# A change to a kernel

A Trainium2 kernel in raw Bass. Each change is traced through the code before it is run; then its result is given, and at the end why.

## The inputs

From the reference program:

~~~python
D_MODEL = 1024
BATCH = 1
SEQ = 256
DEPTH = 1
CHUNK = 64
Q_BLOCK = 2 * CHUNK
HEAD_DIM = 64
CONV_CH = 256
CONV_W = 3
SB_HEADS = 6
FOX_HEADS = 6
SB_DIM = SB_HEADS * HEAD_DIM
FOX_DIM = FOX_HEADS * HEAD_DIM
D_MIX = CONV_CH + SB_DIM + FOX_DIM
D_IN = 3 * CONV_CH + 3 * SB_DIM + 3 * FOX_DIM + FOX_HEADS
N_MOD = 6
N_EXPERTS = 32
TOP_K = 4
D_EXPERT = D_MODEL
SWIGLU_ALPHA = 1.702
SWIGLU_LIMIT = 7.0
EPS = 1e-6
DEPTH_2 = 2
MIX_WIDTH = D_MODEL
A_HEADS = 4
A_HEAD_DIM = MIX_WIDTH // 2 // A_HEADS
A_WIDTH = A_HEADS * A_HEAD_DIM
B_HEADS = 4
B_HEAD_DIM = MIX_WIDTH // 2 // B_HEADS
B_WIDTH = B_HEADS * B_HEAD_DIM
IN_AB = A_WIDTH + 2 * B_WIDTH
CONV_WIDTH = 31
POOL_WINDOWS = (2, 4, 8, 16)
C_GROUPS = len(POOL_WINDOWS)
C_GROUP_DIM = D_MODEL // C_GROUPS
D_FF = int(math.ceil((8 * D_MODEL / 3) / 256) * 256)
N_EVEN = (DEPTH_2 + 1) // 2
N_ODD = DEPTH_2 // 2
RMS_EPS = 1e-6
LN_EPS = 1e-5
_drawn_inputs = setup_inputs
def setup_inputs(seed=0):
    out = dict(first_inputs(seed))
    for name, value in second_inputs(seed + 1).items():
        if name != "x":
            out[name + "_2"] = value
    return out
def setup_inputs(seed=0):
    import zlib
    import numpy as np
    out = dict(_drawn_inputs(seed))
    spreads = {}
    factors = {'sb_q_g': 5.083,
     'sb_k_g': 5.719,
     'fox_q_g': 5.285,
     'fox_k_g': 4.293,
     'router_b': 2.956,
     'b_mlp1': 23.988,
     'b_mlp2': 30.008,
     'conv_b_2': 4.16,
     'conv_ln_b_2': 7.661}
    for name, (base, spread) in spreads.items():
        noise = np.random.default_rng([zlib.crc32(name.encode()), seed]).standard_normal(out[name].shape)
        drawn = base * np.exp(spread * noise) if base else spread * noise
        out[name] = __import__('jax').numpy.asarray(drawn.astype(out[name].dtype))
    for name, factor in factors.items():
        out[name] = (out[name] * factor).astype(out[name].dtype)
    return out
~~~

## The kernel

This version passes the check below. Parts that the changes do not touch are left out, as marked.

~~~python
from contextlib import ExitStack
import numpy as np
import concourse.bass as bass
from concourse import mybir
F32 = mybir.dt.float32
F32R = mybir.dt.float32r
I32 = mybir.dt.int32
ALU = mybir.AluOpType
ACT = mybir.ActivationFunctionType
AX = mybir.AxisListType.X
NRING = 16
SCRATCH = 4096
UNIT = 2048
NEXP = 32
CAP = 64
MORE = 32
LIMIT = CAP + MORE
NFF = 22
BIG = 1.0e30
C_IE, C_T1, C_T2, C_MS, C_CM, C_ONE, C_IOTA, C_END = 0, 384, 512, 640, 768, 1152, 1280, 1408
ROWS = ["norm1_g", "norm2_g", "out_norm_g", "mix0", "mix1", "ffn0", "ffn1"]
RID = {n: i for i, n in enumerate(ROWS)}
GAIN = {"mix0": "mix0", "ffn0": "ffn0", "ffn1": "ffn1"}
CB, CC, CU, SQ, SK, SV, FQ, FK, FV, FL = 0, 256, 512, 768, 1152, 1536, 1920, 2304, 2688, 3072
IN_COLS = [SQ, SK, FV, FQ, FK, SV]
IN_WIDE = [384, 384, 390, 384, 384, 384, 384, 384]
IN_BANKS = [(0, 1), (4, 5), (2, 6), (0, 1), (2, 0), (1, 2), (0, 1), (2, 0)]
PIECES = [(b, kp) for kps in ((0, 1), (2, 3)) for b in range(3) for kp in kps]
PIECES += [(b, kp) for b in range(3, 8) for kp in range(4)]
AT_PIECE = {bk: n for n, bk in enumerate(PIECES)}
HEADS = [range(4), range(4, 6)]
# ... lines 32 to 37 stand in the diff
Y_PARTS = {"sb": (2, 3), "fox": (4, 5, 6, 7), "conv": (0, 1)}
def constants():
    p = np.arange(128)[:, None]
    c = np.arange(128)[None, :]
    t = np.zeros((128, C_END), np.float32)
    t[:, C_IE:C_IE + 384] = (np.arange(384)[None, :] == p + 128)
    t[:, C_T1:C_T1 + 128] = (p <= c)
    t[:, C_T2:C_T2 + 128] = (p > c)
    t[:, C_MS:C_MS + 128] = (p < c)
    causal = np.where(c <= p, 0.0, -BIG)
    t[:, C_CM:C_CM + 128] = causal
    t[:, C_CM + 256:C_CM + 384] = causal
    t[:, C_ONE:C_ONE + 128] = 1.0
    t[:, C_IOTA:C_IOTA + 128] = c % CAP + 1
    return t
def dft_tables():
    def cs(n, scale):
        k = (np.arange(n)[:, None] * np.arange(n)[None, :]) % n
        a = 2.0 * np.pi * k / n
        return np.cos(a) * scale, np.sin(a) * scale
    c2, s2 = cs(256, 1.0 / 16.0)
    c1, s1 = cs(128, 128.0 ** -0.5)
    out = np.zeros((128, 896), np.float32)
# ... lines 61 to 71 left out
        lo = np.clip(pos - w // 2, 0, 256)
        hi = np.clip(pos - w // 2 + w, 0, 256)
# ... lines 74 to 83 left out
    def tick(self, name=None):
        self.n += 1
        if name is not None:
            self.counts[name] = (self.key, self.n)
        return self.sem, 1
# ... lines 89 to 93 left out
LOADS = ["c", "const", "const2", "cumr", "x", "rows", "ab", "fb", "rb", "cw", "cwr", "vr", "gq", "rw", "ab2", "b1", "b2", "ps", "final", "out", "again", "w1_6", "w1_7"]
# ... lines 95 to 111 left out
def ring_order():
# ... lines 113 to 123 left out
    order += [("abc", c) for c in AB] + [("abr", kk) for kk in range(2)] + [("dft",), ("fm",)]
# ... lines 125 to 130 left out
    units, uses, prior, at = {}, [0] * NRING, [None] * NRING, 0
# ... lines 132 to 143 left out
        before = [prior[s]]
        prior[s] = name
# ... lines 146 to 153 left out
def build(nc, I, out, counts, counting):
    with ExitStack() as ctx:
# ... lines 156 to 159 left out
        ring = ctx.enter_context(nc.sbuf_tensor("ring", [128, NRING * UNIT], F32))
# ... lines 161 to 166 left out
        sig = {f"{e}_{s}": Signal(f"{e}_{s}", sem(f"s_{e}_{s}"), counts)
# ... lines 168 to 173 left out
        def done(name):
            if counting and name not in counts:
                return sig["pe_ada"].sem, 1
            key, n = counts[name]
            return sig[key].sem, n
# ... lines 179 to 182 left out
        def landed(name):
            if name in (("w1", 0, 6), ("w1", 0, 7)):
                return s_load[f"w1_{name[2]}"], 16
            s, n, _ = units[held(name)[0]]
# ... lines 187 to 273 left out
        lf, lg, cum = (sm(12).rearrange("p (t h) -> p t h", t=2) for _ in range(3))
# ... lines 275 to 344 left out
        LIN, GLU, SIG = [v1(o_mr, 512), v1(o_mr + 512, 512)], v1(o_mr + 1024, 512), v1(o_qk + 2048, 512)
# ... lines 346 to 421 left out
        def piece(st, n):
            if st == "in":
                name, bufs = ("in", PIECES[n][0], PIECES[n][1] // 2), in_bufs
            elif st == "out":
                name, bufs = ("out", OUT_K[n] // 2), out_bufs
            elif st == "ab":
                name, bufs = ("abc", AB[n // 2]) if n < 8 else ("abr", n // 2 - 4), ab_bufs
            else:
                l = int(st[-1])
                name = (("gate", "up")[n % 4 // 2], l, n // 4) if n < 2 * NFF else ("down", l, (n - 2 * NFF) // 2)
                bufs = ffn_bufs
            hi, lo = bufs[n % len(bufs)]
            m = OUT_K[n] % 2 if st == "out" else n % 2
            if name[0] == "in":
                c = 2 * IN_WIDE[name[1]]
                src = unit(name)[:, c * m:c * m + c].rearrange("p (k n) -> p k n", k=2)
                hi, lo = (w[:, 0:c].rearrange("p (k n) -> p k n", k=2) for w in (hi, lo))
            elif name[0] in ("abc", "gate", "up"):
                src = rows_of(name, 8)[:, :, m * 128:(m + 1) * 128]
                hi, lo = (w.rearrange("p (k n) -> p k n", k=8) for w in (hi, lo))
            elif name[0] == "abr":
                src = rows_of(name, 4)[:, 2 * m:2 * m + 2, :]
                hi, lo = (w.rearrange("p (k n) -> p k n", k=2) for w in (hi, lo))
            else:
                src = rows_of(name, 2)[:, m, :]
            return src, hi, lo, name, len(bufs)
        def emptied(name):
            kind = name[0]
            if kind in ("in", "out", "abc", "abr", "gate", "up", "down"):
                st, n = {
                    "in": lambda: ("in", AT_PIECE[name[1], 2 * name[2] + 1]),
                    "out": lambda: ("out", 2 * OUT_KK.index(name[1]) + 1),
                    "abc": lambda: ("ab", 2 * AB.index(name[1]) + 1),
                    "abr": lambda: ("ab", 9 + 2 * name[1]),
                    "gate": lambda: (f"ffn{name[1]}", 4 * name[2] + 1),
                    "up": lambda: (f"ffn{name[1]}", 4 * name[2] + 3),
                    "down": lambda: (f"ffn{name[1]}", 2 * NFF + 2 * name[2] + 1),
                }[kind]()
                return [(st, "lo", n)]
            if kind == "w1":
                return [("w1", name[1], name[2] + wide(name)), ("w1b", name[1], (0, 1, 2, 2)[name[2] // 2])]
            if kind == "w2":
                return [("w2", name[1], name[2] + wide(name)), ("w2b", name[1])]
            if kind == "dft":
                return [("width", 3)]
            if kind == "outab" and name[1] == 2:
                return [("outab", 3)]
            return [name]
        def mm3(pe, o, lh, ll, rh, rl, first, last):
            pe.matmul(o, lh, rh, start=first, stop=False)
            pe.matmul(o, lh, rl, start=False, stop=False)
            return pe.matmul(o, ll, rh, start=False, stop=last)
        def skip(e, s, n0):
# ... lines 475 to 479 left out
        def _(pe):
# ... lines 481 to 488 left out
            def turn(src, m, bank, name):
                for k in (2 * m, 2 * m + 1):
                    for i in range(2):
                        o = (k % 2) * 256 + i * 128
                        t = pe.transpose(PS[:, bank, o:o + 128], src(i, k), ident)
# ... lines 494 to 507 left out
            def mod_turned(h):
                b, v = MODS[h]
                o = 3 * h, 16 - 16 * h
                pe.wait_ge(*done(f"mod {'AB'[h]}"))
# ... lines 512 to 514 left out
                t.then_inc(*P.tick(f"mod {'AB'[h]} turned"))
# ... lines 516 to 542 left out
            def project(*pieces):
                for n in pieces:
                    b, kp = PIECES[n]
                    w = IN_WIDE[b]
                    _, hi, lo, _, _ = piece("in", n)
# ... lines 548 to 749 left out
            def out_tile(n, i, ns):
                _, hi, lo, _, _ = piece("out", n)
                k = OUT_K[n]
                c = slice(512 * ns, 512 * ns + 512)
# ... lines 754 to 1046 left out
            def expert(e, here):
# ... lines 1048 to 1050 left out
                for m in range(2, 8):
# ... lines 1052 to 1087 left out
                    if more and m == 5:
# ... lines 1089 to 1095 left out
                        then = pe.value_load(cnt[0:1, e + 1:e + 2], min_val=0, max_val=256)
                    if more and m == 6:
                        if b < 7 and e:
                            pe.wait_ge(*done(("xgt", b + 1, q)))
                        second_gather(e + 1, then > CAP)
# ... lines 1101 to 1107 left out
                if more:
# ... lines 1109 to 1115 left out
                    second_start(e + 1, then > CAP)
# ... lines 1117 to 1149 left out
                return then if more else None
# ... lines 1151 to 1168 left out
            with pe.If(over > LIMIT):
                then = here
                for e in range(NEXP - 6, NEXP):
                    then = expert(e, then)
# ... lines 1173 to 1202 left out
            with pe.Else():
                for Q, n in counted:
                    Q.n = n
                then = here
                for e in range(NEXP - 6, NEXP):
                    then = expert(e, then)
# ... lines 1209 to 1230 left out
            for n in range(8):
                c = 2 * AB[n // 2] + n % 2
                _, hi, lo, _, _ = piece("ab", n)
                pe.wait_ge(*done(("ab", "lo", n)))
# ... lines 1235 to 1239 left out
                t.then_inc(*P.tick(("ab", "used", n)))
                if n == 0:
                    vectors_turned()
            for u in range(4):
                _, hi, lo, _, _ = piece("ab", 8 + u)
                pe.wait_ge(*done(("ab", "lo", 8 + u)))
# ... lines 1246 to 1250 left out
                t.then_inc(*P.tick(("ab", "used", 8 + u)))
# ... lines 1252 to 1293 left out
            def some(gen, n=1):
                for _ in range(n):
# ... lines 1296 to 1329 left out
            part = out_ab(0)
            some(part)
            spread_roots(0)
            some(part, 2)
            part = out_ab(1)
            some(part)
            centre(1)
            for i in range(2):
                for ns in range(2):
                    some_out_ab(i, ns, range(3, 4))
                    if (i, ns) == (0, 1):
                        spread_sums(1)
            pe.wait_ge(*landed(("outab", 2)))
            pe.wait_ge(*done(("yc", 0)))
            some_out_ab(0, 0, range(4, 6))
            spread_roots(1)
            some_out_ab(0, 1, range(4, 6))
            some_out_ab(1, 0, range(4, 6))
            pe.wait_ge(*landed(("outab", 3)))
            pe.wait_ge(*done(("yc", 1)))
            for ns in range(2):
                some_out_ab(0, ns, range(6, 8))
            some_out_ab(1, 0, range(6, 8))
# ... lines 1353 to 1359 stand in the diff
                    bg, bu = [(gu, gu + 1), (gu + 2, gu + 3)][j % 2]
                    for bank in (bg, bu):
                        for m in range(2):
                            n = 4 * j + 2 * (bank == bu) + m
                            _, hi, lo, _, _ = piece(st, n)
                            pe.wait_ge(*done((st, "lo", n)))
                            if bank == bg and m == 0 and j >= 2:
                                pe.wait_ge(*done((st, "gated", j - 2)))
                            for k in range(8):
                                if n == 0 and k % 2 == 0:
                                    turned_ready(st, k)
                                t = mm3(pe, PS[:, bank, m * 256:(m + 1) * 256], hi[:, k, :], lo[:, k, :], HTH[:, k, :],
                                        HTL[:, k, :], k == 0, k == 7)
                            t.then_inc(*P.tick((st, "used", n)))
                def down(k, i, ns):
                    _, hi, lo, _, _ = piece(st, 2 * NFF + k)
                    pe.wait_ge(*done((st, "lo", 2 * NFF + k)))
                    return mm3(pe, PS[:, 4 - gu + 2 * i + ns, :], FTH[:, k, i * 128:(i + 1) * 128],
                               FTL[:, k, i * 128:(i + 1) * 128], hi[:, ns * 512:(ns + 1) * 512],
                               lo[:, ns * 512:(ns + 1) * 512], k == 0, k == NFF - 1)
                for k in range(NFF - 4):
                    if k % 2 == 0:
                        pe.wait_ge(*done((st, "f", k // 2)))
                    for i, ns in LAST:
                        t = down(k, i, ns)
                    t.then_inc(*P.tick((st, "used", 2 * NFF + k)))
                pe.wait_ge(*done((st, "f", NFF // 2 - 1)))
                for ks in ((NFF - 4, NFF - 3), (NFF - 2, NFF - 1)):
                    for ns in range(2):
                        for k in ks:
                            t = down(k, 0, ns)
# ... lines 1391 to 1398 stand in the diff
            pt = unit(("pool",)).rearrange("p (g b n) -> p g b n", g=4, b=2)
# ... lines 1400 to 1406 stand in the diff
                                  pt[:, k // 2, i, c], start=i == 0 and k % 2 == 0, stop=i == 1 and k % 2 == 1)
# ... lines 1408 to 1415 stand in the diff
                for g in range(4):
                    b = 2 * i + g // 2
                    pe.wait_ge(*done(("pooled", g)))
                    for c in range(2):
                        t = pe.matmul(PS[:, b, (g % 2) * 256:(g % 2) * 256 + 256],
                                      HT[:, 2 * g + c, i * 128:(i + 1) * 128], pm[:, 2 * g + c, :],
                                      start=c == 0, stop=c == 1)
                    if g % 2:
# ... lines 1424 to 1430 stand in the diff
            def lo(st, n):
                src, h, l, _, _ = piece(st, n)
                dve.wait_ge(*done((st, "hi", n)))
                dve.tensor_tensor(l, src, h.bitcast(F32), ALU.subtract).then_inc(*V.tick((st, "lo", n)))
            def mod_done(b, bank):
                last = {"A": ("modA", 3), "B": ("modB", 3), 1: ("ada", 1, 7), 2: ("scale2", 3), 3: ("gate2", 3)}
                at = {"A": 0, "B": 2, 1: 1, 2: 2, 3: 0}[b]
                dve.wait_ge(*done(last[b]))
                dve.tensor_tensor(modr[:, at, :], PS[:, bank, :], modr[:, at, :], ALU.add).then_inc(*V.tick(f"mod {b}"))
            def a1s1(h):
                v, ks = MODS[h][1], slice(4 * h, 4 * h + 4)
                dve.wait_ge(*done(f"mod {'AB'[h]} turned"))
                dve.scalar_tensor_tensor(out=a1[:, ks], in0=v[:, 1, :], scalar=1.0, in1=gcol[:, ks, RID["norm1_g"]],
                                         op0=ALU.add, op1=ALU.mult).then_inc(*V.tick(f"a1 {'AB'[h]}"))
                dve.tensor_copy(s1[:, ks], v[:, 0, :]).then_inc(*V.tick(f"s1 {'AB'[h]}"))
            def h_part(*ks):
                for k in ks:
                    dve.wait_ge(*done(("xT", k // 2)))
                    dve.wait_ge(*done(f"s1 {'AB'[k // 4]}"))
                    dve.tensor_scalar(hT[:, k, :], xT[:, k, :], a1[:, k:k + 1], s1[:, k:k + 1], ALU.mult,
                                      ALU.add).then_inc(*V.tick(("hT", k)))
            def h_low(*ks):
                for k in ks:
                    dve.wait_ge(*done(("hTH", k)))
                    dve.wait_ge(*done(("hT", k)))
                    dve.tensor_tensor(hTL[:, k, :], hT[:, k, :], hTH[:, k, :].bitcast(F32), ALU.subtract).then_inc(
# ... lines 1457 to 1471 left out
            dve.tensor_tensor(S_, halves[:, :, 0, :], halves[:, :, 1, :], ALU.add).then_inc(*V.tick("S"))
# ... lines 1473 to 1489 left out
            dve.wait_ge(s_load["ab"], 96)
# ... lines 1491 to 1549 left out
            def log_forget():
                dve.wait_ge(*done("lg"))
                dve.scalar_tensor_tensor(out=lf, in0=fl, scalar=0.0, in1=lg, op0=ALU.min, op1=ALU.subtract).then_inc(
# ... lines 1553 to 1561 left out
            def sb_beta(g):
                dve.wait_ge(*done(("sp", g)))
                dve.scalar_tensor_tensor(out=SLB[g], in0=Z[g], scalar=0.0, in1=SL[g], op0=ALU.min,
                                         op1=ALU.subtract).then_inc(*V.tick(("beta", g)))
            def sb_log(g):
                dve.wait_ge(*done(("beta", g)))
                dve.tensor_tensor(SL[g], SLB[g], Z[g], ALU.subtract).then_inc(*V.tick(("sl", g)))
# ... lines 1569 to 1616 left out
            def y_sum(name, src, g0, n):
                dve.wait_ge(*done(("y squares", name)))
                dve.tensor_reduce(gr[:, :, g0:g0 + n], src.rearrange("p t (h d) -> p t h d", d=64), AX, ALU.add).then_inc(
# ... lines 1620 to 1728 left out
            def y_low(*ks):
                for k in ks:
                    o, g = (k % 2) * 256, gk("out_norm_g")(k)
                    dve.wait_ge(*done(("yH", k | 1)))
                    dve.scalar_tensor_tensor(out=yL(k)[:, :], in0=PS[:, YB[k // 2], o:o + 256], scalar=g,
                                             in1=yH[:, k, :].bitcast(F32), op0=ALU.mult, op1=ALU.subtract).then_inc(
# ... lines 1735 to 1784 left out
            def h_rest(i, c0, c1):
                dve.wait_ge(*done(("HH", i)))
                for c in range(2):
                    dve.scalar_tensor_tensor(out=apart(HL[:, i, :], c0, c1)[:, :, c, :], in0=pairs(X[:, i, :], c0, c1)[:, :, c, :],
                                             scalar=rr[i], in1=apart(HH[:, i, :].bitcast(F32), c0, c1)[:, :, c, :],
                                             op0=ALU.mult, op1=ALU.subtract).then_inc(*V.tick(("HL", i)))
# ... lines 1791 to 1824 left out
            def slots(Q, out, src, name):
                dve.tensor_tensor(out, CT(C_IOTA, out.shape[3]).rearrange("p (t q z) -> p t q z", t=1, q=1).to_broadcast(
                    [128, 2, out.shape[2], out.shape[3]]), src.rearrange("p t (q o) -> p t q o", o=1).to_broadcast(
# ... lines 1828 to 1869 left out
            def glu(Q, s, b, nb, gs, after, n_in, n_hid, n_sig, n_out, o=0, turn=0):
                c = slice(o, o + 256 * nb)
                L, G = LIN[s][:, c], GLU[:, c]
                if turn:
                    U = PF[:, 512 * b:512 * (b + nb)].rearrange("p (a q two) -> p q a two", q=turn, two=2)
                    GO, LO = (w.rearrange("p (q a) -> p q a", q=turn) for w in (G, L))
                else:
                    U = PS[:, b:b + nb, :].rearrange("p b (n two) -> p b n two", two=2)
                    GO, LO = (w.rearrange("p (b n) -> p b n", b=nb) for w in (G, L))
# ... lines 1879 to 1882 left out
                dve.scalar_tensor_tensor(out=L, in0=L, scalar=1.0, in1=G, op0=ALU.add, op1=ALU.mult).then_inc(
# ... lines 1884 to 1888 left out
            def ob(tick, s, bank, after, n_f, n_h, n_l):
# ... lines 1890 to 1892 left out
                dve.tensor_tensor(OBL[s], OBF, OBH[s].bitcast(F32), ALU.subtract).then_inc(*tick(n_l))
# ... lines 1894 to 1904 left out
            def xgt2(Q, x, nz, after, name):
                dve.wait_ge(*done(after))
                for n, (m, op) in enumerate(((a2, ALU.mult), (sh2, ALU.add))):
                    src = x if n else PS[:, 2, 0:8 * nz].rearrange("p (k z) -> p k z", k=8)
                    if n:
                        dve.wait_ge(*Q.now())
                    dve.tensor_tensor(x, src, m.rearrange("p (k o) -> p k o", o=1).to_broadcast([128, 8, nz]),
# ... lines 1912 to 1929 left out
            for e in range(NEXP):
# ... lines 1931 to 1952 left out
                if more:
# ... lines 1954 to 1959 left out
                    then = dve.value_load(cnt[0:1, e + 1:e + 2], min_val=0, max_val=256)
                    with dve.If(then > CAP):
# ... lines 1962 to 1991 left out
                here = then
# ... lines 1993 to 2030 left out
            def add(i, ns, src, after, name):
                xs = X[:, i, ns * 512:(ns + 1) * 512]
                dve.wait_ge(*done(after))
                dve.tensor_tensor(xs, xs, src, ALU.add).then_inc(*V.tick((name, i, ns)))
# ... lines 2035 to 2040 left out
                dve.tensor_scalar(rb[i], sqs[i][0], 1.0 / 1024, 1e-6, ALU.mult, ALU.add).then_inc(*V.tick(("rb", l, i)))
            def normed(l, i):
                scale(l, i)
                for n, c in enumerate((slice(0, 256 << (1 - i)), slice(256 << (1 - i), 1024))):
                    dve.tensor_scalar(XN[:, i, c], X[:, i, c], rr[i], None, ALU.mult).then_inc(*V.tick(("normed", l, i, n)))
            def low(l, i, qs):
                for q, b, ks in turns(l, i):
                    if q in qs:
                        dve.wait_ge(*done(("HTH", l, i, q)))
                        for k in ks:
                            c = slice(128 * i, 128 * i + 128)
                            t = dve.scalar_tensor_tensor(out=HTL[:, k, c], in0=turn_at(b, k, l, i),
                                                         scalar=gk(GAIN[l])(k), in1=HTH[:, k, c].bitcast(F32),
                                                         op0=ALU.mult, op1=ALU.subtract)
                        t.then_inc(*V.tick(("HTL", l, i, q)))
            for i in range(2):
                dve.wait_ge(*done(("acc", NEXP - 2, i)))
                dve.wait_ge(*done(("acc2", NEXP - 1)))
                dve.wait_ge(*done(("a acc", NEXP - 1, 2, i)))
                for ns in range(2):
                    add(i, ns, PS[:, 4 * i + ns, :], ("back", NEXP - 1, i), "x2")
                if i == 0:
                    base("mix0", 0)
# ... lines 2064 to 2070 stand in the diff
            low("mix0", 1, [2, 3])
            lo("ab", 1)
            dve.wait_ge(*done("taps turned"))
            dve.tensor_copy(v1(o_cw2, 124), PS[:, 7, 0:124]).then_inc(*V.tick())
            dve.wait_ge(*done("vectors turned"))
            dve.tensor_copy(v1(o_cw2 + 124, 12), PS[:, 6, 0:12]).then_inc(*V.tick("vectors"))
            dve.scalar_tensor_tensor(out=CMX, in0=ones, scalar=-1.0 / 128, in1=ident, op0=ALU.mult, op1=ALU.add).then_inc(
                *V.tick("centring"))
            def u_of(h):
                dve.wait_ge(*done(("g sigmoid", h)))
                dve.wait_ge(*done("u zeroed"))
                dve.tensor_tensor(uT[:, 2 * h:2 * h + 2, 15:271], PS[:, h, :].rearrange("p (c n) -> p c n", c=2),
                                  SGm[:, 2 * h:2 * h + 2, :], ALU.mult).then_inc(*V.tick(("u", h)))
            def taps(h):
                last = [("u", h), ("u", h)]
                for w in range(31 - NPT):
                    for m in range(2):
                        c = 2 * h + m
                        dve.wait_ge(*done(last[m]))
                        last[m] = ("tap", h, w, m)
                        if w == 0:
                            dve.tensor_scalar(cp(c), uT[:, c, 0:256], cw2[:, c, 0:1], cb2[:, c:c + 1], ALU.mult,
                                              ALU.add).then_inc(*V.tick(last[m]))
# ... lines 2094 to 2101 left out
            def some(gen, n):
                for _ in range(n):
# ... lines 2104 to 2121 left out
            for n in range(2, 6):
                lo("ab", n)
            u_of(0)
            t0, t1 = taps(0), taps(1)
            lo("ab", 6)
            some(t0, 1)
            for n in range(7, 10):
                lo("ab", n)
                some(t0, 2)
            u_of(1)
            lo("ab", 10)
            some(t0, 2)
            lo("ab", 11)
# ... lines 2135 to 2157 left out
            low("ffn0", 0, [0])
            add(1, 1, PS[:, 7, :], ("outab", 3), "x3")
            low("ffn0", 0, [1])
            normed("ffn0", 1)
            low("ffn0", 1, range(4))
            def ffn(l, n):
                st, gu = f"ffn{l}", 4 - 4 * l
                for j in range(NFF // 2):
                    while n < 4 * j + 8:
                        lo(st, n)
                        n += 1
                    bg, bu = [(gu, gu + 1), (gu + 2, gu + 3)][j % 2]
                    o = (j % 2) * 512
                    sg, tmp = SGF[:, o:o + 512], TA[:, o:o + 512]
                    h = FTH[:, 2 * j:2 * j + 2, :].rearrange("p c n -> p (c n)")
                    l_ = FTL[:, 2 * j:2 * j + 2, :].rearrange("p c n -> p (c n)")
                    dve.wait_ge(*done((st, "sigmoid", j)))
                    dve.tensor_tensor(sg, sg, PS[:, bg, :], ALU.mult).then_inc(*V.tick())
                    dve.wait_ge(*V.now())
                    dve.tensor_tensor(tmp, sg, PS[:, bu, :], ALU.mult).then_inc(*V.tick((st, "gated", j)))
                    dve.wait_ge(*done((st, "fh", j)))
                    dve.tensor_tensor(l_, tmp, h.bitcast(F32), ALU.subtract).then_inc(*V.tick((st, "f", j)))
                while n < 3 * NFF:
                    lo(st, n)
                    n += 1
            V = sig["dve_ffn0"]
            ffn(0, 2)
            pt = unit(("pool",)).rearrange("p (g b n) -> p g b n", g=4, b=2)
            def pool_scaled(i):
# ... lines 2187 to 2193 stand in the diff
                    add(i, ns, PS[:, 2 * i + ns, :], ("ffn0", "down", i, ns), "x4")
                base("pool", i)
                pool_scaled(i)
            lo("ffn1", 0)
            V = sig["dve_pool"]
            for g in (1, 3):
                dve.wait_ge(*done(("pool",) if g == 3 else ("pool mm", g)))
                dve.tensor_copy(HT[:, 2 * g:2 * g + 2, :].rearrange("p c n -> p (c n)"), PS[:, 4 + g, :]).then_inc(
                    *V.tick(("pooled", g)))
            add(0, 0, PS[:, 0, :], ("mixed1", 0, 0), "x5")
            add(0, 1, PS[:, 1, :], ("mixed1", 0, 1), "x5")
            base("ffn1", 0)
            add(1, 0, PS[:, 2, :], ("mixed1", 1, 0), "x5")
            normed("ffn1", 0)
            add(1, 1, PS[:, 3, :], ("pmap",), "x5")
            base("ffn1", 1)
            normed("ffn1", 1)
            low("ffn1", 0, [0])
            low("ffn1", 1, [0, 1])
            low("ffn1", 0, [1])
            low("ffn1", 1, [2, 3])
            lo("ffn1", 1)
            V = sig["dve_ffn1"]
            ffn(1, 2)
# ... lines 2218 to 2225 left out
            for ns in range(2):
                c = slice(512 * ns, 512 * ns + 512)
# ... lines 2228 to 2235 left out
        def _(act):
            S = sig["act_ada"]
            def hi(st, n):
                src, h, _, name, nb = piece(st, n)
                act.wait_ge(*landed(name))
                if n >= nb:
                    act.wait_ge(*done((st, "used", n - nb)))
                act.activation(h, src, ACT.Copy).then_inc(*S.tick((st, "hi", n)))
# ... lines 2244 to 2259 left out
            def h_high(*ks):
                for k in ks:
                    act.wait_ge(*done(("xT", k // 2)))
                    act.wait_ge(*done(f"s1 {'AB'[k // 4]}"))
# ... lines 2264 to 2335 left out
            def y_square(name, dst, src, *after):
                for a in after:
                    act.wait_ge(*done(a))
                act.activation(dst, src, ACT.Square).then_inc(*S.tick(("y squares", name)))
# ... lines 2340 to 2432 left out
            def square2(i, ns):
                c = slice(512 * ns, 512 * ns + 512)
# ... lines 2435 to 2498 left out
            for e in range(NEXP):
# ... lines 2500 to 2503 left out
                if more:
# ... lines 2505 to 2508 left out
                    then = act.value_load(cnt[0:1, e + 1:e + 2], min_val=0, max_val=256)
# ... lines 2510 to 2513 left out
                else:
                    for h in range(2):
                        c = slice(256 * h, 256 * h + 256)
# ... lines 2517 to 2534 left out
                here = then
# ... lines 2536 to 2556 left out
                    act.wait_ge(*S.now())
                act.activation(rs[:, 4:5], eps, ACT.Sqrt).then_inc(*S.tick())
            def squares(l, name, i):
                for ns in range(2):
                    c = slice(512 * ns, 512 * ns + 512)
                    act.wait_ge(*done((name, i, ns)))
                    act.activation(XS[:, i, c], X[:, i, c], ACT.Square, accum_out=sqs[i][ns]).then_inc(
                        *S.tick(None if ns else ("sq", l, i)))
                    if ns:
                        act.wait_ge(*S.now())
                        act.wait_ge(*done(("rb", l, i)))
                        act.activation(rr[i], sqs[i][1], ACT.Sqrt, scale=1.0 / 1024, bias=rb[i]).then_inc(
                            *S.tick(("sd", l, i)))
                    yield
            def both(l, name, i):
                for _ in squares(l, name, i):
                    pass
            def high(l, i, qs):
                for q, b, ks in turns(l, i):
                    if q in qs:
                        act.wait_ge(*done(("n turned", l, i, q)))
                        for k in ks:
                            t = act.activation(HTH[:, k, 128 * i:128 * i + 128], turn_at(b, k, l, i), ACT.Copy,
# ... lines 2580 to 2588 stand in the diff
            high("mix0", 1, [2, 3])
            hi("ab", 1)
            def sigmoid_table():
                act.wait_ge(*S.now())
                act.activation(rs[:, 4:5], eps, ACT.Sigmoid).then_inc(*S.tick())
            def g_sigmoid(h):
                act.wait_ge(*done(("ab", "used", 4 * h + 3)))
                act.activation(pair(SGm, h), PS[:, 2 + h, :], ACT.Sigmoid).then_inc(*S.tick(("g sigmoid", h)))
            sigmoid_table()
            for n in range(2, 6):
                hi("ab", n)
            g_sigmoid(0)
            def shifted(h):
                act.wait_ge(*done(("u", h)))
                for w in range(NPT):
                    at = 31 - NPT + w
                    q = h * (NPT - 1) + w - 1
                    if w and q >= 8:
                        act.wait_ge(*done(("tapped", (q - 8) // (NPT - 1), (q - 8) % (NPT - 1) + 1)))
                    for m in range(2):
                        c = 2 * h + m
                        o = tap_buf(h, w)[:, 256 * m:256 * m + 256] if w else PC[:, c, :]
                        t = act.activation(o, uT[:, c, at:at + 256], ACT.Copy, scale=cw2[:, c, at:at + 1])
                    t.then_inc(*S.tick(("shifted", h, w)))
                    yield
            def some(gen, n):
                for _ in range(n):
                    next(gen, None)
            part = shifted(0)
            for n in range(6, 10):
                hi("ab", n)
                some(part, 2)
            g_sigmoid(1)
            hi("ab", 10)
            some(part, 1)
            hi("ab", 11)
# ... lines 2625 to 2627 left out
            act.wait_ge(*done(("ab", "used", 11)))
# ... lines 2629 to 2696 left out
            high("ffn0", 0, [0, 1])
            next(part)
            high("ffn0", 1, range(4))
            def ffn(l, n):
                st, gu = f"ffn{l}", 4 - 4 * l
                for j in range(NFF // 2):
                    while n < 4 * j + 8:
                        hi(st, n)
                        n += 1
                    o = (j % 2) * 512
                    sg, tmp = SGF[:, o:o + 512], TA[:, o:o + 512]
                    act.wait_ge(*done((st, "used", 4 * j + 3)))
                    if j >= 2:
                        act.wait_ge(*done((st, "f", j - 2)))
                    act.activation(sg, PS[:, gu + 2 * (j % 2), :], ACT.Sigmoid).then_inc(*S.tick((st, "sigmoid", j)))
                    act.wait_ge(*done((st, "gated", j)))
                    act.activation(FTH[:, 2 * j:2 * j + 2, :].rearrange("p c n -> p (c n)"), tmp, ACT.Copy).then_inc(
                        *S.tick((st, "fh", j)))
                while n < 3 * NFF:
                    hi(st, n)
                    n += 1
            S = sig["act_ffn0"]
            ffn(0, 2)
# ... lines 2720 to 2731 left out
            high("ffn1", 0, [0])
            high("ffn1", 1, [0, 1])
            high("ffn1", 0, [1])
            high("ffn1", 1, [2, 3])
            S = sig["act_ffn1"]
            ffn(1, 2)
# ... lines 2738 to 2745 left out
        def _(pool):
            G = sig["pool_front"]
            def small(n, dst, src):
                pool.dma_start(dst, src).then_inc(s_load[n], 16)
# ... lines 2750 to 2754 left out
            for q in range(2):
                small("ab", modr[64 * q:64 * q + 1, 0:3:2, :],
# ... lines 2757 to 2762 left out
            for q in range(4):
                small("ab", modr[32 * q:32 * q + 1, 1, :], I["b_ada"][:, 2048 + 512 * q:2560 + 512 * q])
# ... lines 2765 to 2769 left out
            pool.memset(v1(o_hT, 1536), 0.0).then_inc(*G.tick("KZ blank"))
            pool.wait_ge(*done("mod A turned"))
            pool.memset(modr[:, 0, :], 0.0).then_inc(*G.tick("mod 0 zeroed"))
            pool.wait_ge(*done("mod B turned"))
            pool.memset(modr[:, 2, :], 0.0).then_inc(*G.tick("mod 2 zeroed"))
# ... lines 2775 to 2779 left out
            pool.wait_ge(*G.now())
            pool.memset(KZ[64:66, 0:6:2, :], 1.0).then_inc(*G.tick())
            pool.memset(KZ[0:2, 1:6:2, :], 1.0).then_inc(*G.tick("KZ zeroed"))
# ... lines 2783 to 2788 left out
            pool.memset(QZ[64:66, 0:6:2, :], 1.0).then_inc(*G.tick())
            pool.memset(QZ[0:2, 1:6:2, :], 1.0).then_inc(*G.tick("QZ ones"))
# ... lines 2791 to 2793 left out
            def strict(g, after, name):
# ... lines 2795 to 2797 left out
                pool.tensor_tensor(d, d, CT(C_MS).rearrange("p (b n) -> p b n", b=1).to_broadcast(
                    [128, 2 * len(HEADS[g]), 128]), ALU.mult).then_inc(*G.tick(name))
            def tapped(g):
# ... lines 2801 to 2803 left out
                for w in range(3):
                    pool.tensor_tensor(vw[g][w], PJ[:, :, CC + 128 * g:CC + 128 * g + 128],
                                       cwb[:, w:w + 1, 128 * g:128 * g + 128].to_broadcast([128, 2, 128]),
                                       ALU.mult).then_inc(*G.tick(("vw", g)))
# ... lines 2808 to 2816 left out
            def y_norm(seg, after, name):
                c0, n, g0 = seg
                pool.wait_ge(*done(("y rec", after)))
                for i in range(2):
                    rb = gr[:, i, g0:g0 + n].rearrange("p (g o) -> p g o", o=1).to_broadcast([128, n, 64])
                    pool.wait_ge(*done(("fo", i)))
                    pool.tensor_tensor(Y[:, i, g0 * 64:(g0 + n) * 64].rearrange("p (g d) -> p g d", d=64),
                                       PJ[:, i, c0:c0 + n * 64].rearrange("p (g d) -> p g d", d=64), rb,
                                       ALU.mult).then_inc(*G.tick(name))
            y_norm(segs[1], "sb", "Y sb")
            y_norm(segs[0], "conv 1", "Y conv")
            pool.wait_ge(*done("Y conv"))
            for j in range(4):
                small("b1", B1raw[32 * j:32 * j + 32, :], I["b_mlp1"][0][:, j // 2 * 1024:j // 2 * 1024 + 1024])
            pool.wait_ge(*done(("out", "used", 5)))
            for g in range(2):
                small("b2", B2[64 * g:64 * g + 32, :], I["b_mlp2"][0][:, 512 * g:512 * g + 512])
            pool.wait_ge(*done("B1H"))
            for g in range(2):
                p0 = 32 + 64 * g
                pool.tensor_tensor(B1S[p0:p0 + 32, :], B1raw[p0:p0 + 32, :], B1S[p0:p0 + 32, :].bitcast(F32),
                                   ALU.subtract).then_inc(*G.tick("B1S"))
            pool.wait_ge(*done(("HH", 1)))
            upper = v1(o_P + 2048, 512)
            pool.wait_ge(*done(("x1", 1, 1)))
            pool.wait_ge(*done(("rec", "n2", 1)))
            pool.wait_ge(*done("B1S"))
            pool.tensor_tensor(upper, X[:, 1, 512:1024], rr[1].to_broadcast([128, 512]), ALU.mult).then_inc(
                *G.tick("upper scaled"))
            pool.wait_ge(*done("upper scaled"))
            pool.wait_ge(*done(("HH", 1)))
            for c in range(2):
# ... lines 2849 to 2854 stand in the diff
                for w in range(1, NPT):
                    pool.wait_ge(*done(("shifted", h, w)))
                    if w == 1:
                        pool.wait_ge(*done(("shifted", h, 0)))
                    else:
                        pool.wait_ge(*done(("tapped", h, w - 1)))
                    pool.tensor_tensor(pair(PC, h), pair(PC, h), tap_buf(h, w), ALU.add).then_inc(*G.tick(("tapped", h, w)))
            pool.wait_ge(*done(("outab", 3)))
            small("ps", PSC, I["pool_scale_2"][0:1, :].to_broadcast([128, 1024]))
            pm = unit(("pmap",)).rearrange("p (g c e) -> p g c e", g=4, c=2)
            pool.wait_ge(s_load["ps"], 16)
            pool.wait_ge(*landed(("pmap",)))
            for g in range(4):
                for c in range(2):
                    pool.tensor_scalar(pm[:, g, c, :], pm[:, g, c, :], gk("mix1")(2 * g + c), None, ALU.mult).then_inc(
                        *G.tick())
            pool.wait_ge(*G.now())
            for g in range(4):
                for c in range(2):
                    pool.tensor_tensor(pm[:, g, c, :], pm[:, g, c, :], PSC[:, 256 * g:256 * g + 256], ALU.mult).then_inc(
                        *G.tick("map scaled"))
            pool.wait_ge(*done(("pmap",)))
            small("final", FG, I["final_g_2"].rearrange("(a n) -> a n", a=1).to_broadcast([128, 1024]))
        @block.sync
        def _(sp):
            def fill(name, view, src):
                s, _, before = units[name]
# ... lines 2882 to 2884 left out
                sp.dma_start(view(ring[:, s * UNIT:(s + 1 + wide(name)) * UNIT]), src).then_inc(s_slot[s], 16)
# ... lines 2886 to 2888 left out
            def small(n, dst, src):
                sp.dma_start(dst, src).then_inc(s_load[n], 16)
# ... lines 2891 to 2902 left out
            def mod_half(part, k):
                for c in range(2):
                    rows = I["w_ada"][0][256 * k + 128 * c:256 * k + 128 * c + 128, 0:2048]
                    fill((part, k), lambda u: u[:, 1024 * c:1024 * c + 1024].rearrange("p (q n) -> p q n", q=2),
                         rows.rearrange("p (q h n) -> p h q n", q=2, h=2)[:, "AB".index(part[-1]), :, :])
# ... lines 2908 to 2965 left out
            for c in AB:
                fill_rows(("abc", c), I["w_in_ab_2"][0], 0, 8, 512 + 256 * c, 256)
# ... lines 2968 to 2986 left out
            for hf in range(2):
                c = slice(512 * hf, 512 * hf + 512)
# ... lines 2989 to 3005 left out
    arrays.update(const=constants(), dft=dft_tables(), pool=pool_tables())
# ... lines 3007 to 3012 left out
~~~

## The check

Each version is built for the chip and then run in the instruction-level simulator with its race detector on. The run must end, and the outputs must be finite and agree with the reference within bounds. A version can fail by a data race, a semaphore race, a deadlock, NaN or inf, wrong values, a read of memory that it has not written, or a refusal by the build. The simulator fills memory that was never written with NaN and refuses most reads of bytes that still belong to an earlier tile.

## Change 1, to the kernel above

~~~diff
--- before.py
+++ after.py
@@ -32,6 +32,7 @@
 AB = (0, 2, 1, 3)
 NPT = 13
 YB = (5, 6, 7, 4)
+POOL_COLS = (slice(0, 136), slice(120, 256))
 OUT_K = (2, 3, 4, 5, 0, 1, 6, 7)
 OUT_KK = (1, 2, 0, 3)
 YL_AT = (0, 6, 2, 5, 1, 3, 4, 7)
@@ -1353,7 +1354,7 @@
             some_out_ab(1, 1, range(4, 6))
             turned("ffn0", 0)
             some_out_ab(1, 1, range(6, 8))
-            def ffn(l, then):
+            def ffn(l):
                 st, gu = f"ffn{l}", 4 - 4 * l
                 turned(st, 1)
                 for j in range(NFF // 2):
@@ -1391,8 +1392,6 @@
                         if k == NFF - 1:
                             t.then_inc(*P.tick((st, "down", 0, ns)))
                 for ns in range(2):
-                    if ns:
-                        then()
                     for k in range(NFF - 4, NFF):
                         t = down(k, 1, ns)
                     t.then_inc(*P.tick((st, "down", 1, ns)))
@@ -1400,7 +1399,7 @@
             pm = unit(("pmap",)).rearrange("p (g e) -> p g e", g=8)
             def pool_over(i):
                 pe.wait_ge(*done(("pool scaled", i)))
-                c = slice(0, 256) if i == 0 else slice(120, 256)
+                c = POOL_COLS[i]
                 for k in range(8):
                     o = (k % 2) * 256
                     t = pe.matmul(PS[:, 4 + k // 2, o + c.start:o + c.stop], X[:, i, k * 128:(k + 1) * 128],
@@ -1408,8 +1407,9 @@
                     if i and k % 2:
                         t.then_inc(*P.tick(("pool",) if k == 7 else ("pool mm", k // 2)))
             P = sig["pe_ffn0"]
-            ffn(0, lambda: pool_over(0))
+            ffn(0)
             P = sig["pe_pool"]
+            pool_over(0)
             pool_over(1)
             pe.wait_ge(*done("map scaled"))
             for i in range(2):
@@ -1424,7 +1424,7 @@
                         t.then_inc(*P.tick(("pmap",) if (i, g) == (1, 3) else ("mixed1", i, g // 2)))
             turned("ffn1", 0)
             P = sig["pe_ffn1"]
-            ffn(1, lambda: None)
+            ffn(1)
         @block.vector
         def _(dve):
             V = sig["dve_ada"]
@@ -2064,7 +2064,6 @@
             base("mix0", 1)
             normed("mix0", 0)
             normed("mix0", 1)
-            lo("ab", 0)
             low("mix0", 0, [0])
             low("mix0", 1, [0, 1])
             low("mix0", 0, [1])
@@ -2187,7 +2186,7 @@
                 scale("pool", i)
                 if i == 0:
                     dve.wait_ge(*landed(("pool",)))
-                w = pt[:, :, i, :] if i == 0 else pt[:, :, i, 120:256]
+                w = pt[:, :, i, POOL_COLS[i]]
                 dve.tensor_scalar(w, w, rr[i], None, ALU.mult).then_inc(*V.tick(("pool scaled", i)))
             for i in range(2):
                 for ns in range(2):
@@ -2580,9 +2579,9 @@
                                                scale=gk(GAIN[l])(k))
                         t.then_inc(*S.tick(("HTH", l, i, q)))
             root_table()
+            hi("ab", 0)
             both("mix0", "x2", 0)
             both("mix0", "x2", 1)
-            hi("ab", 0)
             high("mix0", 0, [0])
             high("mix0", 1, [0, 1])
             high("mix0", 0, [1])
@@ -2849,6 +2848,9 @@
                 pool.tensor_tensor(apart(HL[:, 1, :], 512, 1024)[:, :, c, :], pairs(upper, 0, 512)[:, :, c, :],
                                    apart(HH[:, 1, :].bitcast(F32), 512, 1024)[:, :, c, :], ALU.subtract).then_inc(
                     *G.tick("HL upper"))
+            src, high, low, _, _ = piece("ab", 0)
+            pool.wait_ge(*done(("ab", "hi", 0)))
+            pool.tensor_tensor(low, src, high.bitcast(F32), ALU.subtract).then_inc(*G.tick(("ab", "lo", 0)))
             pool.wait_ge(*done(("HTL", "mix0", 1, 1)))
             pool.memset(v1(o_f + 1024, 4 * UP), 0.0).then_inc(*G.tick("u zeroed"))
             for h in range(2):
~~~

### Trace

1. The hunks in order.
 - `POOL_COLS = (slice(0, 136), slice(120, 256))`: a new constant.
 - PE `ffn(l, then)` becomes `ffn(l)`, and the `then()` call between the last two `down` groups goes.
 - `pool_over`: `c = POOL_COLS[i]`, so tile 0 writes columns 0:136 of each 256-column half of banks 4 to 7.
 - `pool_over(0)` runs after `ffn(0)`, under `P = sig["pe_pool"]`; `ffn(1)` loses its empty lambda.
 - DVE loses `lo("ab", 0)`.
 - DVE `pool_scaled` scales `pt[:, :, i, POOL_COLS[i]]`.
 - ACT `hi("ab", 0)` moves from after the two `both("mix0", ...)` calls to just after `root_table()`.
 - Pool gains a wait on `("ab", "hi", 0)` and a subtract that ticks `("ab", "lo", 0)`.

2. Do the narrower columns drop anything? The table rows use `lo = pos - w // 2` and `hi = lo + w`, with w at most 16. A token of tile 0 is at most 127, so it reaches pos - 8 <= 127, that is pos <= 135. Slice 0:136 holds all of it. For tile 1 the first pos has pos + 7 >= 128, so 121; slice 120:256 holds it. No contribution is lost.

3. Do the PSUM bits still work? Bank 4, i = 0, k = 0 has start set and writes 0:136. By the Trainium skill's PSUM page, start clears the written-bits of the whole 2 KiB bank on the quadrants written. k = 1 without start writes 256:392 with bits clear, so it overwrites. At i = 1, k = 0 writes 120:256: columns 120:136 have their bits set and add, while 136:256 have clear bits and overwrite. k = 1 repeats this at 376:512. Last bank, k = 6 and 7, is the same. All 512 columns are written before `dve.tensor_copy(..., PS[:, 4 + g, :])`. Stale bytes in 136:256 are overwritten, not added. By the page's rule for the bits this closes.

4. Does moving `pool_over(0)` disturb counts or order? Its only increment is under `if i and k % 2`, so i = 0 increments nothing and neither signal's count moves. It waits for `("pool scaled", 0)`, which DVE reaches after the `x4` adds of tile 0, on `("ffn0", "down", 0, ns)`; those ticks precede the new place. Tile 1's downs are now all issued before PE blocks, so no cycle forms. Banks 4 to 7 were last used by the gate and up results, whose DVE reads end before `("f", NFF // 2 - 1)`, on which PE waited before the last downs. The scale covers exactly the columns that the matmul reads. This closes.

5. Is the Pool subtract legal? `piece("ab", 0)` gives n // 2 = 0, AB[0] = 0, name `("abc", 0)`, m = 0; `src` is `[128, 8, 128]` of the ring, and hi and lo have the same shape. All operands lie in SBUF, where GpSimd may read and write. The existing Pool subtract into `B1S`, which also takes a `.bitcast(F32)` input, has the same form. Build refusal is not indicated.

6. Can the Pool wait deadlock? Pool stands after `HL upper`, then waits for ACT's `hi("ab", 0)`. ACT waits there for `landed(("abc", 0))`, a ring fill. The next Pool work, `u zeroed`, was already waiting for `("HTL", "mix0", 1, 1)`, which is later. Nothing printed in that chain needs Pool. PE meets `done(("ab", "lo", 0))` through the Pool signal, since `done` looks the key up by name. No cycle appears.

7. Are the hi and lo buffers free at the earlier time? `hi` waits only for `landed(name)` when n < nb. Formerly both writes followed ACT's waits for `("x2", i, ns)`, hence `("back", NEXP - 1, i)`. Now they may run beside the end of the last expert. What `ab_bufs` overlaps is in lines left out, so this remains open and carries no finding.

8. Reuse of the lo buffer: piece nb has `hi` wait for `("ab", "used", 0)`, which PE ticks after waiting for `("ab", "lo", 0)`; DVE's later `lo` waits for that hi. Ordered through PE; this closes.

9. Who now protects `src`, the ring slot that Pool reads? `emptied(("abc", 0))` returns `[("ab", "lo", 1)]`, from `2 * AB.index(name[1]) + 1` with index 0. Both halves, m = 0 and m = 1, lie in that one unit. Formerly `lo("ab", 0)` and `lo("ab", 1)` were both DVE increments of the same signal in program order, so reaching lo 1's count implied that lo 0 had been counted. Now lo 0 increments Pool's G signal and lo 1 DVE's V. `emptied` is unchanged, so the refill of the slot takes only DVE's count.

10. Does lo 1 follow Pool's read in some other way? DVE's `lo("ab", 1)` waits for `("ab", "hi", 1)` and comes after `low("mix0", 1, [2, 3])`. ACT's `hi("ab", 1)` follows `high("mix0", ...)`, which waits for `("n turned", ...)` from PE. Those turns depend on `normed` from DVE. No printed wait in this chain names Pool's G or PE's `("ab", "used", 0)`, unless nb were 1, when `hi` 1 would wait for used 0. The length of `ab_bufs` is left out. PE's first wait for `("ab", "lo", 0)` stands in the ab loop; the turns that feed mix0 must precede its matmuls. Pool's own next tick, `u zeroed`, reaches DVE only in `u_of(0)`, after lo 1.

11. Is the slot refilled at all? NRING is 16. After `("abc", 0)` come three more abc units, two abr, dft, fm, outab units and then 33 units for each ffn, so the ring wraps. At the wrap SP waits for `emptied` of the prior holder and issues `sp.dma_start(view(ring[...]), src)`. The fills in between wait for older holders, the experts' units, whose `w1`/`w2` names are not after Pool's read. SP's other waits near there are left out, and the printed ones give no edge. Thus Pool's read of `("abc", 0)` and the DMA write into the same slot have no ordering semaphore. In time the read is probably far ahead of the refill, so values would likely stay right; the race detector judges ordering, not luck.

12. Other waits lost with DVE's `lo("ab", 0)`: DVE's later operations wait by name for HTH, and `lo("ab", 1)` waits for its own hi. Nothing else hangs on it.

13. Ranking: the first and firmest fault is step 9, a DMA write into a ring slot whose Pool read the release name no longer covers. Step 7 could add an earlier race on the ab buffers, of the same kind. The deadlock and legality closed. The forecast is a data race; the remaining doubt is the unseen length of `ab_bufs` and SP's unseen waits.

Verdict before the run: it fails with a data race (chance of passing: 27 in 100).

### Result

The version failed with a data race.

~~~text
RaceCondition: Single-core race (core 0)
WRITE(ring) without proper synchronization with prior op READ(ring) which is Pool instruction #83, but this WRITE is only synchronized with Pool instructions through #82. The current op is SDMA packets on HWDGE queue of SP (qSPDynamicHW) engines 0,1,2,3,4,5,6,7,8,9,10,11,12,13,14,15 (#270 on engine 0).
Prior Instruction I-36754 :  PL TensorTensor wait:S[s_act_mix]>=2 out=[dt.float32r@wm01_100_set:[[1024, 128], [1, 1024]]] in=[dt.float32@ring_set+28672:[[32768, 128], [256, 8], [1, 128]], dt.float32@wm00_99_set:[[1024, 128], [1, 1024]]] op=AluOpType.subtract  update:S[s_pool_front]++1
Current Instruction I-38356 :  SP DMACopy wait:S[s_dve_mix]>=19 out=[dt.float32@ring_set+28672:[[32768, 128], [1024, 2], [1, 1024]]] in=[dt.float32@in_w_out_ab_2_set+262144:[[1024, 128], [131072, 2], [1, 1024]]] queue=qSPDynamicHW mode=Copy oob_is_err=True cce_op=AluOpType.bypass single_packet=False ant_dge_precooked=True  update:S[s_slot14]+=16
~~~

## Why change 1 failed

Another version passed the same check. Against the failing version:

~~~diff
--- before.py
+++ after.py
@@ -32,7 +32,6 @@
 AB = (0, 2, 1, 3)
 NPT = 13
 YB = (5, 6, 7, 4)
-POOL_COLS = (slice(0, 136), slice(120, 256))
 OUT_K = (2, 3, 4, 5, 0, 1, 6, 7)
 OUT_KK = (1, 2, 0, 3)
 YL_AT = (0, 6, 2, 5, 1, 3, 4, 7)
@@ -448,6 +447,8 @@
             return src, hi, lo, name, len(bufs)
         def emptied(name):
             kind = name[0]
+            if name == ("abc", AB[0]):
+                return [("ab", "lo", 0), ("ab", "lo", 1)]
             if kind in ("in", "out", "abc", "abr", "gate", "up", "down"):
                 st, n = {
                     "in": lambda: ("in", AT_PIECE[name[1], 2 * name[2] + 1]),
@@ -1399,7 +1400,7 @@
             pm = unit(("pmap",)).rearrange("p (g e) -> p g e", g=8)
             def pool_over(i):
                 pe.wait_ge(*done(("pool scaled", i)))
-                c = POOL_COLS[i]
+                c = slice(0, 256) if i == 0 else slice(120, 256)
                 for k in range(8):
                     o = (k % 2) * 256
                     t = pe.matmul(PS[:, 4 + k // 2, o + c.start:o + c.stop], X[:, i, k * 128:(k + 1) * 128],
@@ -2186,7 +2187,7 @@
                 scale("pool", i)
                 if i == 0:
                     dve.wait_ge(*landed(("pool",)))
-                w = pt[:, :, i, POOL_COLS[i]]
+                w = pt[:, :, i, :] if i == 0 else pt[:, :, i, 120:256]
                 dve.tensor_scalar(w, w, rr[i], None, ALU.mult).then_inc(*V.tick(("pool scaled", i)))
             for i in range(2):
                 for ns in range(2):
~~~

The message's read is the new Pool instruction I-36754, `pool.tensor_tensor(low, src, high.bitcast(F32), ALU.subtract)`. It reads `ring_set+28672`, and 28672 / 2048 = slot 14, the half m = 0 of unit `("abc", 0)`. The write is I-38356, SP's refill of slot 14 from `w_out_ab_2` at element 262144, row 256.

SP's printed wait is only `S[s_dve_mix]>=19`, very likely the count of `("ab", "lo", 1)`: `emptied` still returned `[(st, "lo", n)]` with n = 2 * 0 + 1. While DVE did both pieces in order, that one count also covered piece 0. Now piece 0 ticks `s_pool_front`, which the printed wait of this DMA does not name. Hence the message's "only synchronized with Pool instructions through #82", while the read is #83.

The rule comes from the message and the code: a slot's release must cover every reader. In the passing version, `return [("ab", "lo", 0), ("ab", "lo", 1)]` adds Pool's count to the release, which is a real cure.

A chip has the same missing edge. The Trainium skill's architecture page says engines run in parallel and synchronise only through semaphores. A late Pool read could take the new weights. Pool probably runs well ahead, so damage would be rare; not run.

The trace in hindsight. The forecast was right. Step 9 decided it: `emptied` unchanged while lo 0 moved to Pool's signal; step 10 showed that no printed wait restores the order.



The message confirms step 11's answer that the slot is refilled: slot 14 is, from `w_out_ab_2`, with a DVE count as its only printed wait. Step 11's account of the fills in between rested on left-out lines.

Step 7's doubt over the earlier `hi("ab", 0)` rested on the unseen `ab_bufs`. The passing version keeps that move and Pool's subtract, and the simulator reported no race there. The narrowed columns of steps 2 and 3 were taken out again in the passing version, so no run shows their result.

To carry over. When one of two reads of a ring unit moves to another engine, check that the unit's release name still covers both: a count on one engine's signal stands for an earlier read only if both run in order on that engine or that engine has waited for the earlier read.
